# A change to a kernel

A Trainium2 kernel in raw Bass. Each change is traced through the code before it is run; then its result is given, and at the end why.

## The inputs

From the reference program:

~~~python
D_MODEL = 1024
BATCH = 1
SEQ = 1024
DEPTH = 1
DEC_BATCH = 8
DEC_SEQ = 1
PAST_LEN = 2048
PAGE_SIZE = 128
RW_HEADS = 8
RW_HEAD = 64
RW_WIDTH = RW_HEADS * RW_HEAD
DECAY_LORA = 64
AAA_LORA = 64
GATE_LORA = 128
RW_COLS = 3 * RW_WIDTH + DECAY_LORA + AAA_LORA + GATE_LORA
RW_GN_EPS = 1e-5 * RW_HEAD * RW_HEAD
DA_HEADS = 4
DA_QK = 64
DA_V = 2 * DA_QK
DA_QK_WIDTH = 2 * DA_HEADS * DA_QK
DA_V_WIDTH = DA_HEADS * DA_V
DA_COLS = 2 * DA_QK_WIDTH + DA_V_WIDTH
GATE_COLS = 2 * D_MODEL
IN_COLS = RW_COLS + DA_COLS + GATE_COLS
D_FF = 128 * ((8 * D_MODEL // 3 + 127) // 128)
ROPE_THETA = 10000.0
Q_BLOCK = 128
NORM_EPS = 1e-6
F32 = jnp.float32
kernel_name = "rwkv7_diffattn_macaron_hybrid_step"
~~~

The reference program's inputs, by name, type and shape:

~~~text
x_prompt: float32 [1, 1024, 1024]
x_sample: float32 [8, 1, 1024]
cache_k: float32 [1, 160, 128, 8, 64]
cache_v: float32 [1, 160, 128, 4, 128]
state_wkv: float32 [1, 8, 8, 64, 64]
state_shift: float32 [1, 8, 1792]
page_table: int32 [8, 16]
ffn1_norm: float32 [1, 1024]
ffn1_up: float32 [1, 1024, 5632]
ffn1_down: float32 [1, 2816, 1024]
mix_norm: float32 [1, 1024]
w_in: float32 [1, 1024, 5376]
gate_bias: float32 [1, 2048]
rw_mu: float32 [1, 1792]
rw_w0: float32 [1, 512]
rw_w2: float32 [1, 64, 512]
rw_a0: float32 [1, 512]
rw_a2: float32 [1, 64, 512]
rw_g2: float32 [1, 128, 512]
rw_k_k: float32 [1, 512]
rw_k_a: float32 [1, 512]
rw_r_k: float32 [1, 8, 64]
rw_ln_w: float32 [1, 512]
rw_ln_b: float32 [1, 512]
da_lq1: float32 [1, 64]
da_lk1: float32 [1, 64]
da_lq2: float32 [1, 64]
da_lk2: float32 [1, 64]
da_subln: float32 [1, 512]
w_proj_a: float32 [1, 512, 1024]
w_proj_b: float32 [1, 512, 1024]
w_out: float32 [1, 1024, 1024]
ffn2_norm: float32 [1, 1024]
ffn2_up: float32 [1, 1024, 5632]
ffn2_down: float32 [1, 2816, 1024]
final_norm: float32 [1024]
~~~

## The kernel

This version passes the check below. Parts that the changes do not touch are left out, as marked.

~~~python
import concourse.bass as bass
from concourse import mybir
from concourse.alu_op_type import AluOpType as ALU
from contextlib import ExitStack
import math
import numpy as np
F32 = mybir.dt.float32
F32R = mybir.dt.float32r
I32 = mybir.dt.int32
ACT = mybir.ActivationFunctionType
AX = mybir.AxisListType.X
ds = bass.ds
P = 128
D = 1024
KT = D // P
NP = 1024
NS = 8
NT = NP + NS
NCH = 3
CH = NT // NCH
# ... lines 21 to 23 left out
RW_COLS = 3 * RW + 256
ZT = RW_COLS // P
HP = 4
QT0, VT0, GT0 = ZT, ZT + 2 * HP, ZT + 3 * HP
GT = 2 * KT
C = 128
NC = NP // C
MID = C // 2
# ... lines 32 to 34 left out
EPS = 1e-6
GN_EPS = 1e-5 * 64 * 64
# ... lines 37 to 43 stand in the diff
ROW = {}
NROWS = 0
for _name, _n in PARAMS:
    ROW[_name] = NROWS
    NROWS += _n
# ... lines 49 to 57 stand in the diff
    CONST_AT[_name] = NCONST
    NCONST += _n
def shape_constants():
    table = np.zeros((P, NCONST), np.float32)
    r = np.arange(P)
    def put(name, a):
        table[:, CONST_AT[name]:CONST_AT[name] + a.shape[1]] = a
    put("ident", np.eye(P))
    put("ones", np.ones((P, P)))
    put("block_ones", (r[:, None] // 64 == r[None, :] // 64) * 1.0)
    put("top_ones", (r[:, None] < 64) * np.ones((P, P)))
    put("bottom_ones", (r[:, None] >= 64) * np.ones((P, P)))
# ... lines 70 to 78 stand in the diff
        half = 2 << l
        put(f"level{l}", ((s // (2 * half) == t // (2 * half)) & (s // half % 2 == 0) & (t // half % 2 == 1)) * 1.0)
# ... lines 81 to 99 left out
LINES = [
# ... lines 101 to 105 left out
    [("k_saved", 16 * HP), ("b_back", 16 * HP)], [("k_stored0", 16 * HP), ("kp_back", 16 * HP)],
# ... lines 107 to 136 stand in the diff
    "vector": ["w_split0", "w_split1", "psum_free0", "psum_free1"],
    "tensor": ["unit_done0", "unit_done1"],
}
class Events(dict):
# ... lines 141 to 153 left out
    def make(self, name):
        return self.ctx.enter_context(self.nc.semaphore("s_" + name))
# ... lines 156 to 158 left out
    def at(self, name, n):
        return self[name], n + self.base.get(name, 0)
def build(nc, A):
    ctx = ExitStack()
    with ctx:
        ev = Events(nc, ctx)
# ... lines 165 to 167 left out
        def at(name, cols, offset=None, dt=F32):
            if offset is None:
                offset = place[0]
                place[0] = (place[0] + cols * 4 + 31) // 32 * 32
            return nc.alloc_sbuf_tensor_at(name, [P, cols], dt, offset=offset)
# ... lines 173 to 177 left out
        def tiles(name, first, n, dt=F32):
# ... lines 179 to 194 left out
        span = at("mid_decay", HP * NC)[:, :].rearrange("p (h c) -> p h c", h=HP)
# ... lines 196 to 203 left out
        def K(name, n=None):
            width = n or dict(CONST_COLS)[name]
            first = CONST_AT[name]
            if first >= CONST_AT[LOOP_CONSTS]:
                first -= CONST_AT[LOOP_CONSTS]
                return masks[:, first:first + width]
            return const[:, first:first + width]
# ... lines 211 to 248 left out
        Rf, Kf, Vf = tiles("r_mix", 28, HP), tiles("k_new", 12, HP), tiles("v_mix", 36, HP)
        KKn = tiles("kk", 16, HP)
        Bf = tiles("b_vec", 20, HP)
        CUM = tiles("cum_y", 4, HP)
# ... lines 253 to 259 left out
        def work(n):
            for p in pools:
                if p[1] + n <= p[0].shape[1]:
# ... lines 263 to 279 stand in the diff
        dg = cols("row_diag", 8, 5 * 512).rearrange("p (v b j) -> p v b j", v=5, b=NS)
# ... lines 281 to 295 left out
        PS = ctx.enter_context(nc.psum_tensor("ps", [P, 8, 512], F32))
# ... lines 297 to 300 left out
        def ps4(bank, first=0, n=64):
            return PS[:, bank, first:first + HP * n].rearrange("p (h n) -> p h n", h=HP)
        def rows(name):
            src = A[name].rearrange("l h n -> l (h n)") if name == "rw_r_k" else A[name]
# ... lines 305 to 345 left out
        def bc(a, n):
# ... lines 347 to 352 stand in the diff
            return T[:, t % 2, 0:KT * n].rearrange("p (k n) -> p k n", k=KT)
        def settle(eng):
            if eng is nc.scalar:
                nc.scalar.activation(idle[:, 0:1], idle[:, 1:2], ACT.Copy)
            else:
                nc.gpsimd.tensor_tensor(idle[:, 2:3], idle[:, 1:2], idle[:, 1:2], ALU.add)
# ... lines 359 to 373 stand in the diff
        @block.sync
        def _(sp):
            def load_unit(s, c, src, nk=KT, second=None):
                sp.wait_ge(*ev.at(f"w_split{s}", c))
                h = HP
                sp.dma_start(stg[s][:, 0:h, :], src[:, 0:h]).then_inc(ev[f"w_loaded{s}"], 16)
# ... lines 380 to 456 left out
        def _(pool):
# ... lines 458 to 503 left out
                    nc.gpsimd.tensor_tensor(zm[:, 1:NP], z[:, 0:NP - 1], z[:, 1:NP], ALU.subtract).then_inc(ev["z_diff"], 1)
# ... lines 505 to 516 left out
                        nc.gpsimd.tensor_tensor(bh, bh, kkh, ALU.mult).then_inc(ev["b_made"], 1)
                        nc.gpsimd.tensor_tensor(kf[:, h, :], kf[:, h, :], fac, ALU.mult).then_inc(ev["kp_made"], 1)
# ... lines 519 to 534 left out
            pool.wait_ge(*ev.at("z_stored0", 16 * ring_before(ZT)))
            pool.wait_ge(*ev.at("z_stored1", 16 * ring_before(ZT + 1)))
            pool.wait_ge(*ev.at("z_rows_stored", 32))
            for dst, src, done in ((KKn, kk_save, "kk_back"), (Bf, b_save, "b_back"), (Kf, kp_save, "kp_back"),
# ... lines 539 to 574 stand in the diff
            pool.wait_ge(*ev.at("state_new", HP))
# ... lines 576 to 578 left out
            pool.wait_ge(*ev.at("ya_split", HP))
# ... lines 580 to 600 left out
        def _(act):
# ... lines 602 to 704 left out
            def side_move(i, k, kind, a, j):
                act.wait_ge(*ev.at("side_made", i + 1))
                src, third = PS[:, 6 + i % 2, :], slice(j * CH, (j + 1) * CH)
# ... lines 708 to 732 left out
                if kind == "back":
                    now = slice(3 * j * P, 3 * j * P + 3 * P if j < 2 else NT)
# ... lines 735 to 821 left out
            def decays(c):
                if c:
                    act.wait_ge(*ev.at("ck_rt", c))
                    act.wait_ge(*ev.at("cum_back1", 16))
                for h in range(HP):
                    last = sc.activation(Pb[:, h, :], CUMX[h][:, c, :], ACT.Exp, scale=LOGDECAY)
                last.then_inc(ev["ck_p"], 1)
                for h in range(HP):
                    last = sc.activation(Pinv[:, h, :], CUMX[h][:, c, 1:C + 1], ACT.Exp, scale=-LOGDECAY)
                last.then_inc(ev["ck_p"], 1)
# ... lines 832 to 858 stand in the diff
                act.wait_ge(*ev.at("y_var", h + 1))
                sc.activation(rstd, rstd, ACT.Sqrt).then_inc(ev["y_root"], 1)
                act.wait_ge(*ev.at("y_final", h + 1))
                sc.activation(YA[0][:, h, :], T[:, 0, :], ACT.Copy).then_inc(ev["ya_high"], 1)
# ... lines 863 to 888 left out
        def _(dve):
            ev.prime(dve, "vector")
            v = nc.vector
            def in_turn(instruction):
                dve.drain()
# ... lines 894 to 984 left out
            def rope(dst, u):
                s = u % 2
                for b in range(4):
                    src, to = slice(32 * b, 32 * b + 32), slice(32 * (b ^ 1), 32 * (b ^ 1) + 32)
# ... lines 989 to 1008 left out
                    in_turn(v.tensor_copy(vsam[:, h, :], T[:, s, NP:NT]).then_inc(ev["vsam_made"], 1))
# ... lines 1010 to 1019 left out
            def q_diag(b):
                if b:
                    dve.wait_ge(*ev.at("side_made", SIDE_AT["q", b - 1, 0]))
                in_turn(v.tensor_tensor(Qdg.rearrange("p (h n) -> p h n", h=HP), over_heads(K("ident")),
                                bc(qsam[:, :, b:b + 1], P), ALU.mult).then_inc(ev["q_diag"], 1))
# ... lines 1025 to 1033 left out
            def decay_sums(h):
                dve.wait_ge(*ev.at("side_moved", SIDE_AT["w", h, 2]))
                in_turn(v.tensor_copy(wsam[:, h, :], run[:, NP:NT]).then_inc(ev["wsam_made"], 1))
                for c in range(NC + 1):
                    now = run[:, max(0, c * C - MID):min(NP, c * C + MID)]
                    done = v.tensor_tensor_scan(now, K("ones", C if 0 < c < NC else MID), now, 0.0, ALU.mult, ALU.add)
# ... lines 1040 to 1060 left out
                in_turn(v.tensor_tensor(kkh, kkh, fac, ALU.mult).then_inc(ev["kk_made"], 1))
# ... lines 1062 to 1079 left out
                    in_turn(v.tensor_copy(zlast[:, :, m:m + 1], z[:, NP - 1:NT].unsqueeze(2)).then_inc(ev["z_last"], 1))
# ... lines 1081 to 1125 left out
                    in_turn(v.tensor_tensor(Wp, two[:, 0], two[:, 1], ALU.subtract).then_inc(ev["s_weights"], 1))
                    two = sexp.rearrange("p (n a) -> p a n", a=2)
                    in_turn(v.tensor_tensor(wself, two[:, 0], two[:, 1], ALU.subtract).then_inc(ev["s_weights"], 1))
# ... lines 1129 to 1141 left out
                in_turn(v.tensor_tensor(diag, diag, K("causal").unsqueeze(1).broadcast_to([P, 2, P]), ALU.add))
# ... lines 1143 to 1156 left out
                in_turn(v.scalar_tensor_tensor(p1, p1, inv[:, 0:1], p2, ALU.mult, ALU.subtract).then_inc(ev["w_ready"], 1))
                if qi >= 4:
                    dve.wait_ge(*ev.at("w_trans_hi", step + 1 - 4 * HP))
                    in_turn(v.tensor_copy(wT[s][:, 512:n], PS[:, 5, 0:n - 512]).then_inc(ev["w_hi_moved"], 1))
# ... lines 1161 to 1170 left out
            dve.wait_ge(*ev.at("o_sums", 1))
            in_turn(v.tensor_scalar(ch3(rmix[0:HP]), dense[0][0:HP], 1.0 / P, EPS, ALU.mult, ALU.add).then_inc(ev["o_mean"], 1))
# ... lines 1173 to 1211 stand in the diff
            dve.wait_ge(*ev.at("w_sample", 1))
            for h in range(HP):
                for n, vec in enumerate((KKn[:, h, NP:NT], wsam[:, h, :], Bf[:, h, NP:NT], Kf[:, h, NP:NT], Rf[:, h, NP:NT])):
                    in_turn(v.tensor_tensor(dg[:, n], K("ident_stack").unsqueeze(1).broadcast_to([P, NS, 64]),
                                    vec.unsqueeze(2).broadcast_to([P, NS, 64]), ALU.mult).then_inc(ev["row_diag"], 1))
# ... lines 1217 to 1233 left out
                in_turn(v.scalar_tensor_tensor(ch3(t0), dense[0], -1.0 / 64, ch3(y), ALU.mult, ALU.add).then_inc(ev["y_centred"], 1))
                dve.wait_ge(*ev.at("y_sq_sum", h + 1))
                in_turn(v.tensor_scalar(ch3(rstd), dense[1], 1.0 / 64, GN_EPS, ALU.mult, ALU.add).then_inc(ev["y_var"], 1))
# ... lines 1237 to 1245 left out
                in_turn(v.tensor_tensor(ch3(t0), ch3(t0), dense[1], ALU.mult).then_inc(ev["y_final"], 1))
                dve.wait_ge(*ev.at("ya_high", h + 1))
                in_turn(v.tensor_tensor(YA[1][:, h, :], t0, YA[0][:, h, :].bitcast(F32), ALU.subtract).then_inc(ev["ya_split"], 1))
# ... lines 1249 to 1268 left out
                    in_turn(v.tensor_tensor(ch3(T[:, 0, :]), ch3(ga), dense[0], ALU.mult).then_inc(ev["merge_a_free"], 1))
# ... lines 1270 to 1272 left out
                    in_turn(v.tensor_tensor(T[:, 0, :], T[:, 0, :], T[:, 1, :], ALU.add).then_inc(ev["merge_full"], 1))
# ... lines 1274 to 1302 left out
        def _(pe):
            ev.prime(pe, "tensor")
            mm = nc.tensor.matmul
# ... lines 1306 to 1361 left out
            nc.tensor.transpose(PS[:, 5, 0:NROWS], prow[0:NROWS, :], K("ident")[0:NROWS, 0:NROWS])
            nc.tensor.transpose(PS[:, 5, P:P + NS * ZT], srow[0:NS * ZT, :], K("ident")[0:NS * ZT, 0:NS * ZT])\
# ... lines 1364 to 1447 left out
                        last = nc.tensor.transpose(out[0:NS, h * P:(h + 1) * P], (vsam if a else ksam)[:, h, :], K("ident"))
# ... lines 1449 to 1457 left out
                    last = nc.tensor.transpose(out[0:9 * ZT, 0:P], flat(zlast), K("ident"))
# ... lines 1459 to 1554 left out
            for h in range(HP):
                pe.wait_ge(*ev.at("o_sq", h + 1))
                for j in range(NCH):
                    last = mm(dense[0][0:HP, j], osel[:, HP * h:HP * h + HP], osq[:, h, j * CH:(j + 1) * CH],
                              start=(h == 0), stop=(h == HP - 1))
# ... lines 1560 to 1656 stand in the diff
            last.then_inc(ev["wkv_trans"], 1)
            pe.wait_ge(*ev.at("ck_y_out", NC))
            pe.wait_ge(*ev.at("wkv_made", 1))
            for h in range(HP):
                pe.wait_ge(*ev.at("row_diag", 5 * h + 5))
# ... lines 1662 to 1718 left out
                    last = nc.tensor.transpose(PSf[0:n, b + k * P:b + (k + 1) * P], X[:, k, t * P:t * P + n], K("ident"))
# ... lines 1720 to 1730 left out
def kernel(**inputs):
# ... lines 1732 to 1737 left out
    for name in _INS:
        a = _np.ascontiguousarray(inputs[name])
        arrays["in_" + name] = a
        A[name] = nc.dram_tensor("in_" + name, a.shape, _mybir.dt.from_np(a.dtype), kind="ExternalInput").ap()
    for name, a in zip(("const_table", "const_rotary", "const_fresh"), shape_constants()):
        arrays[name] = _np.ascontiguousarray(a)
        A[name] = nc.dram_tensor(name, a.shape, F32, kind="ExternalInput").ap()
    for name, shape in _OUTS:
        A[name] = nc.dram_tensor("out_" + name, shape, F32, kind="ExternalOutput").ap()
# ... lines 1747 to 1749 left out
~~~

## The check

Each version is built for the chip and then run in the instruction-level simulator with its race detector on. The run must end, and the outputs must be finite and agree with the reference within bounds. A version can fail by a data race, a semaphore race, a deadlock, NaN or inf, wrong values, a read of memory that it has not written, or a refusal by the build. The simulator fills memory that was never written with NaN and refuses most reads of bytes that still belong to an earlier tile.

## Change 1, to the kernel above

~~~diff
--- before.py
+++ after.py
@@ -37,7 +37,7 @@
 LAM_INIT = 0.8 - 0.6 * math.exp(0.0)
 SCALE = 64 ** -0.5
 LOGDECAY = -math.exp(-0.5)
-LEVELS = 6
+LEVELS = 5
 PARAMS = [("ffn1_norm", 8), ("mix_norm", 8), ("ffn2_norm", 8), ("final_norm", 8), ("gate_bias", 16),
           ("rw_mu", ZT), ("rw_w0", 4), ("rw_a0", 4), ("rw_k_k", 4), ("rw_k_a", 4), ("rw_r_k", 4),
           ("rw_ln_w", 4), ("rw_ln_b", 4), ("da_subln", 4)]
@@ -49,9 +49,9 @@
 ROW["lambda"] = NROWS
 NROWS += 2
 CONST_COLS = [("ident", 128), ("ones", 128), ("block_ones", 128), ("top_ones", 128), ("bottom_ones", 128),
-              ("causal", 128), ("ident_stack", 64), ("strict_neg", 128), ("strict", 128), ("incl", 128),
-              ("pair_ts_neg", 128), ("pair_st", 128)] + [(f"level{l}", 128) for l in range(LEVELS)]
-LOOP_CONSTS = "strict_neg"
+              ("causal", 128), ("ident_stack", 64), ("strict", 128), ("incl", 128), ("strict_neg", 64),
+              ("pair_ts_neg", 64), ("pair_st", 64)] + [(f"level{l}", 64) for l in range(LEVELS)]
+LOOP_CONSTS = "strict"
 CONST_AT = {}
 NCONST = 0
 for _name, _n in CONST_COLS:
@@ -70,9 +70,10 @@
     put("causal", np.where(r[None, :] <= r[:, None], 0.0, -1e30))
     put("ident_stack", (r[:, None] % 64 == np.arange(64)[None, :]) * 1.0)
     s, t = r[:, None], r[None, :]
-    put("strict_neg", (s < t) * -1.0)
     put("strict", (s < t) * 1.0)
     put("incl", (s <= t) * 1.0)
+    s, t = s % 64, t[:, :64]
+    put("strict_neg", (s < t) * -1.0)
     put("pair_ts_neg", ((s // 2 == t // 2) & (s > t)) * -1.0)
     put("pair_st", ((s // 2 == t // 2) & (s < t)) * 1.0)
     for l in range(LEVELS):
@@ -107,30 +108,30 @@
     [("k_stored1", 16 * HP), ("r_back", 16 * HP)], [("row_stored", 32), ("v_back", 16 * HP)],
     [("pages_loaded", 16), ("masks_loaded", 16), ("x_back", 32)], [("z_rows_stored", 32), ("wkv_stored", 16)],
     [("state_stored", 16 * NS)],
-    [("x_moved0", 9), ("kv_moved0", 8), ("probs_made", 64), ("ck_t1_moved", 96), ("y_sq", HP)],
+    [("x_moved0", 9), ("kv_moved0", 8), ("probs_made", 64), ("ck_t1_moved", NC * LEVELS), ("y_sq", HP)],
     [("x_moved1", 9), ("kv_moved1", 8), ("w_lo_moved", 32), ("ck_p", 16), ("y_root", HP)],
     [("x_high", 9), ("side_moved", NSIDE), ("o_moved", 32), ("ck_tok_moved", 24), ("ya_high", HP)],
-    [("x_squared", 9), ("lam_exp", 1), ("z_act", 2), ("s_exp", 2), ("osum_moved", NS), ("ck_r_moved0", NC), ("yb_high", HP)],
-    [("rstd_moved", 3), ("kk_scaled", HP), ("o_sq", HP), ("ck_u_moved0", NC), ("merge_high", KT)],
-    [("kk_sq", HP), ("ck_y_out", NC), ("y_moved1", 4)], [("o_root", 1)],
+    [("x_squared", 9), ("lam_exp", 1), ("z_act", 2), ("s_exp", 2), ("osum_moved", NS), ("ck_r_moved", NC), ("yb_high", HP)],
+    [("rstd_moved", 3), ("kk_scaled", HP), ("o_sq", HP), ("ck_u_moved", 2 * NC), ("merge_high", KT)],
+    [("kk_sq", HP), ("ck_y_out", NC), ("y_moved1", 4)], [("o_root", 1), ("ck_lo_moved", NC)],
     [("tok_clear", 1), ("par_moved", 2), ("lam_prod", 1), ("x_scaled", 9), ("rope_done", 8), ("z_place", ZT), ("neg_max", 32),
-     ("ck_lt", 16), ("row_diag", 5 * HP), ("yb_full", HP), ("merge_full", KT), ("y_moved0", 5)],
-    [("x_low", 9), ("vsam_made", HP), ("z_last", ZT), ("w_ready", 32), ("ck_l_read", 16), ("state_new", HP), ("yb_split", HP),
+     ("ck_lt", NC), ("row_diag", 5 * HP), ("yb_full", HP), ("merge_full", KT), ("y_moved0", 5)],
+    [("x_low", 9), ("vsam_made", HP), ("z_last", ZT), ("w_ready", 32), ("ck_aka", NC), ("state_new", HP), ("yb_split", HP),
      ("merged", KT)],
     [("ksam_made", 1), ("s_self_prod", 1), ("s_max_part", 1), ("s_shifted", 2), ("s_sum_part", 1),
-     ("s_weights", 2), ("o_sample", NS), ("o_mean", 1), ("ck_x", 16), ("wkv_made", 1), ("y_centred", HP)],
-    [("q_diag", NS), ("w_hi_moved", 16), ("ck_ak", 16), ("y_var", HP)],
-    [("wsam_made", HP), ("ck_arb", 16), ("bonus_prod", HP)], [("run_made", HP), ("ck_x_level", 80), ("y_final", HP)],
-    [("kk_made", HP), ("ck_y_level", 96), ("ya_split", HP), ("merge_a_free", KT)], [("z_mixed", ZT), ("ck_r_moved1", NC)],
-    [("norm_inverse", HP), ("ck_u_moved1", NC)],
-    [("x_trans", 18), ("kv_trans", 16), ("scores_done", 32), ("ck_gram", 24), ("rows_made", HP), ("o_spread", HP), ("y_trans", 9)],
-    [("par_trans", 1), ("rstd_rows", 2), ("lam_sums", 1), ("s_sum", 1),
+     ("s_weights", 2), ("o_sample", NS), ("o_mean", 1), ("ck_x", NC), ("wkv_made", 1), ("y_centred", HP)],
+    [("q_diag", NS), ("w_hi_moved", 16), ("ck_akr", NC), ("y_var", HP)],
+    [("wsam_made", HP), ("ck_arb", NC), ("bonus_prod", HP)], [("run_made", HP), ("ck_x_level", NC * (LEVELS - 1)), ("y_final", HP)],
+    [("kk_made", HP), ("ck_y_level", NC * LEVELS), ("ya_split", HP), ("merge_a_free", KT)], [("z_mixed", ZT), ("ck_r_full", NC)],
+    [("norm_inverse", HP), ("ck_s", NC + 1)],
+    [("x_trans", 18), ("kv_trans", 16), ("scores_done", 32), ("ck_blocks", 2 * NC), ("rows_made", HP), ("o_spread", HP), ("y_trans", 9)],
+    [("par_trans", 1), ("rstd_rows", 2), ("lam_sums", 1), ("s_sum", 1), ("ck_dy", NC * LEVELS),
      ("o_sums", 1), ("wkv_trans", 1), ("y_sum", HP), ("tok_summed", 1)],
     [("side_made", NSIDE), ("w_trans_lo", 32), ("ck_tok", 24), ("y_sq_sum", HP)],
-    [("w_trans_hi", 16), ("ck_t1", 96), ("bonus_sum", HP)],
-    [("o_done", 32), ("ck_d", 96), ("g_made", HP), ("merge_a", KT)],
-    [("value_used", 32), ("ck_r", 16)], [("osum_trans", NS), ("ck_u", 16)],
-    [("z_diff", ZT), ("ck_mask", 96)], [("b_made", HP), ("ck_at", NC)], [("kp_made", HP), ("ck_bt", NC)],
+    [("w_trans_hi", 16), ("ck_t1", NC * LEVELS), ("bonus_sum", HP)],
+    [("o_done", 32), ("ck_dx", NC * (LEVELS - 1)), ("g_made", HP), ("merge_a", KT)],
+    [("value_used", 32), ("ck_r", NC)], [("osum_trans", NS), ("ck_u", 16)],
+    [("z_diff", ZT), ("ck_mask", NC * LEVELS)], [("b_made", HP), ("ck_at", NC)], [("kp_made", HP), ("ck_bt", NC)],
     [("s_max_all", 1), ("ck_kt", NC)],
 ]
 PRIMED = {
@@ -263,17 +264,18 @@
                     p[1] += n
                     return p[0][:, p[1] - n:p[1]]
             assert False, "the chunk loop's buffers are full"
-        def per_head(n, count):
-            return [work(HP * n).rearrange("p (h n) -> p h n", h=HP) for _ in range(count)]
-        LTs, btm, Xs, Ys, T1s, arbs = [per_head(C, 2) for _ in range(6)]
-        akx = [work(HP * 2 * C).rearrange("p (h a t) -> p h a t", h=HP, a=2) for _ in range(2)]
+        def per_head(n):
+            return work(HP * n).rearrange("p (h n) -> p h n", h=HP)
+        def both_heads(n):
+            return work(2 * HP * n).rearrange("p (x h n) -> p x h n", x=2, h=HP)
         ar = [work(HP * 2 * C).rearrange("p (h a t) -> p h a t", h=HP, a=2) for _ in range(2)]
-        bts, kts = [per_head(C, 2) for _ in range(2)]
-        vtok, ktok, btok = per_head(C, 3)
-        Pinv, = per_head(C, 1)
-        Pb, = per_head(C + 1, 1)
-        Rs, Us = [work(2 * HP * 64).rearrange("p (x h j) -> p x h j", x=2, h=HP) for _ in range(2)]
-        Ss = per_head(64, 2)
+        aka, akr, arb = [both_heads(C) for _ in range(3)]
+        Xs, Ys, btm = [[both_heads(64) for _ in range(2)] for _ in range(3)]
+        bts, kts = [[per_head(C) for _ in range(2)] for _ in range(2)]
+        LT, LO, T1s, Rs, Us = [both_heads(64) for _ in range(5)]
+        vtok, ktok, btok, Pinv = [per_head(C) for _ in range(4)]
+        Ss = [per_head(64) for _ in range(2)]
+        Pb = per_head(C + 1)
         cumx = cum.rearrange("p (c n) -> p c n", c=NC)
         CUMX = [CUM[:, h, :].rearrange("p (c n) -> p c n", c=NC) for h in range(HP)]
         St = at("state", 2 * KT * P, base)[:, :].rearrange("p (h b j) -> p h b j", h=HP, b=NS)
@@ -347,6 +349,10 @@
             return a.broadcast_to([a.shape[0], a.shape[1], n])
         def over_heads(a):
             return a.unsqueeze(1).broadcast_to([a.shape[0], HP, a.shape[1]])
+        def over_blocks(a):
+            return a.unsqueeze(1).broadcast_to([a.shape[0], 2 * HP, a.shape[1]])
+        def heads8(a):
+            return a.rearrange("p x h n -> p (x h) n")
         halves = (slice(0, 64), slice(64, 128))
         def turned(t):
             n = P if t < 8 else NS
@@ -359,15 +365,14 @@
             eng.drain()
         STEPS = 8 * HP
         FILL_STEP = [s for s in range(HP, STEPS) for _ in range(2 if s >= STEPS - HP else 1)]
-        def level(c, l, x):
-            return c * (2 * LEVELS) + (2 * l + x + 1)
-        L_PS, ABA_PS, ABR_PS = [[ps4(b + x, 0, C) for x in range(2)] for b in (0, 2, 0)]
-        AK_PS = [PS[:, 4 + 2 * x:6 + 2 * x, :].rearrange("p b (h n) -> p (b h) n", h=2) for x in range(2)]
-        T1_PS, DX_PS, DY_PS = [[ps4(b + x, 0, C) for x in range(2)] for b in (2, 4, 0)]
-        TOK_PS = [ps4(6, 0, C), ps4(7, 0, C), ps4(6, 0, C)]
-        R_PS, U_PS = [[ps4(b + x) for x in range(2)] for b in (6, 2)]
-        DS_PS = ps4(4)
-        Y_PS = [ps4(5, 0, C), ps4(0, 0, C)]
+        def level(c, l):
+            return c * LEVELS + l + 1
+        def by_head(bank):
+            return PS[:, bank, :].rearrange("p (x h n) -> p x h n", x=2, h=HP)
+        T1_PS, DX_PS, DY_PS, R_PS, U_PS, L_PS, ABA_PS, LO_PS = [by_head(b) for b in (0, 1, 2, 3, 4, 5, 6, 7)]
+        AKA_PS, AKR_PS, ABR_PS = [PS[:, b:b + 2, :].rearrange("p x (h n) -> p x h n", h=HP) for b in (5, 3, 5)]
+        TOK_PS = [ps4(7, 0, C), ps4(7, 0, C), ps4(3, 0, C)]
+        DS_PS, Y_PS = ps4(3), ps4(4, 0, C)
         VIEW_SC = SC.rearrange("p (b g m) -> p b g m", b=NS, g=PAGES)
         VIEW_W = Wp.rearrange("p (b g h) -> p b g h", b=NS, g=PAGES)
         block = ctx.enter_context(nc.Block())
@@ -539,36 +544,55 @@
                                    (Rf, r_save, "r_back"), (Vf, v_save, "v_back")):
                 for h in range(HP):
                     pool.dma_start(dst[:, h, :], src[h]).then_inc(ev[done], 16)
-            def products(c):
-                now = slice(c * C, (c + 1) * C)
+            def now(c):
+                return slice(c * C, (c + 1) * C)
+            def gram_sides(c):
                 pool.wait_ge(*ev.at("ck_p", 2 * c + 2))
                 if c >= 2:
+                    pool.wait_ge(*ev.at("ck_r", c - 1))
+                nc.gpsimd.tensor_tensor(ar[c % 2][:, :, 0, :], KKn[:, :, now(c)], Pb[:, :, 0:C], ALU.mult).then_inc(ev["ck_at"], 1)
+                nc.gpsimd.tensor_tensor(bts[c % 2], Bf[:, :, now(c)], Pinv, ALU.mult).then_inc(ev["ck_bt"], 1)
+            def keys(c):
+                nc.gpsimd.tensor_tensor(kts[c % 2], Kf[:, :, now(c)], Pinv, ALU.mult).then_inc(ev["ck_kt"], 1)
+            def queries(c):
+                if c >= 2:
                     pool.wait_ge(*ev.at("ck_y", c - 1))
-                nc.gpsimd.tensor_tensor(ar[c % 2][:, :, 0, :], KKn[:, :, now], Pb[:, :, 0:C], ALU.mult).then_inc(ev["ck_at"], 1)
-                nc.gpsimd.tensor_tensor(bts[c % 2], Bf[:, :, now], Pinv, ALU.mult).then_inc(ev["ck_bt"], 1)
-                nc.gpsimd.tensor_tensor(kts[c % 2], Kf[:, :, now], Pinv, ALU.mult).then_inc(ev["ck_kt"], 1)
-                nc.gpsimd.tensor_tensor(ar[c % 2][:, :, 1, :], Rf[:, :, now], Pb[:, :, 1:C + 1], ALU.mult).then_inc(ev["ck_rt"], 1)
+                nc.gpsimd.tensor_tensor(ar[c % 2][:, :, 1, :], Rf[:, :, now(c)], Pb[:, :, 1:C + 1], ALU.mult).then_inc(ev["ck_rt"], 1)
+            def mask(c, l):
+                n = c * LEVELS + l
+                if n >= 2:
+                    pool.wait_ge(*ev.at("ck_t1", n - 1))
+                nc.gpsimd.tensor_tensor(heads8(btm[n % 2]), heads8(LT), over_blocks(K(f"level{l}")), ALU.mult)\
+                    .then_inc(ev["ck_mask"], 1)
+            def first_masks(c):
+                pool.wait_ge(*ev.at("ck_lt", c + 1))
+                mask(c, 0)
+                if c >= 2:
+                    pool.wait_ge(*ev.at("ck_u", 2 * c - 2))
+                y = heads8(Ys[c % 2])
+                nc.gpsimd.tensor_tensor(y, heads8(LT), over_blocks(K("pair_st")), ALU.mult).then_inc(ev["ck_y_pair"], 1)
+                pool.wait_ge(*ev.at("ck_y_pair", c + 1))
+                nc.gpsimd.tensor_tensor(y, y, over_blocks(K("ident_stack")), ALU.add).then_inc(ev["ck_y_first"], 1)
+                mask(c, 1)
             for done in ("kk_back", "b_back", "kp_back", "r_back"):
                 pool.wait_ge(*ev.at(done, 16 * HP))
             pool.wait_ge(*ev.at("masks_loaded", 16))
             pool.wait_ge(*ev.at("o_sums", 1))
-            products(0)
+            gram_sides(0)
+            keys(0)
+            queries(0)
+            first_masks(0)
             for c in range(NC):
-                for l in range(LEVELS):
-                    for x in range(2):
-                        if l == 0:
-                            pool.wait_ge(*ev.at("ck_lt", 2 * c + x + 1))
-                        else:
-                            pool.wait_ge(*ev.at("ck_t1", level(c, l - 1, x)))
-                        nc.gpsimd.tensor_tensor(btm[x], LTs[x], over_heads(K(f"level{l}")), ALU.mult).then_inc(ev["ck_mask"], 1)
-                    if l == 0:
-                        for x in range(2):
-                            nc.gpsimd.tensor_tensor(Ys[x], LTs[x], over_heads(K("pair_st")), ALU.mult).then_inc(ev["ck_y_pair"], 1)
-                        for x in range(2):
-                            pool.wait_ge(*ev.at("ck_y_pair", 2 * c + x + 1))
-                            nc.gpsimd.tensor_tensor(Ys[x], Ys[x], over_heads(K("ident")), ALU.add).then_inc(ev["ck_y_first"], 1)
-                    if l == 2 and c + 1 < NC:
-                        products(c + 1)
+                if c + 1 < NC:
+                    gram_sides(c + 1)
+                mask(c, 2)
+                if c + 1 < NC:
+                    keys(c + 1)
+                mask(c, 3)
+                mask(c, 4)
+                if c + 1 < NC:
+                    queries(c + 1)
+                    first_masks(c + 1)
             pool.wait_ge(*ev.at("wkv_made", 1))
             pool.dma_start(A["wkv_prompt"][0, 0].rearrange("(h two) i j -> i h two j", two=2),
                            wfin[0:64].rearrange("i h (two j) -> i h two j", two=2)).then_inc(ev["wkv_stored"], 16)
@@ -832,27 +856,42 @@
             def move(c, k, dst):
                 act.wait_ge(*ev.at("ck_tok", 3 * c + k + 1))
                 sc.activation(dst, TOK_PS[k], ACT.Copy).then_inc(ev["ck_tok_moved"], 1)
+            def t1_move(c, l):
+                act.wait_ge(*ev.at("ck_t1", level(c, l)))
+                sc.activation(heads8(T1s), heads8(T1_PS), ACT.Copy).then_inc(ev["ck_t1_moved"], 1)
+            def solution(p, half):
+                act.wait_ge(*ev.at("ck_u", 2 * p + half + 1))
+                q = halves[half]
+                sc.activation(heads8(Us)[q], heads8(U_PS)[q], ACT.Copy, scale=-1.0).then_inc(ev["ck_u_moved"], 1)
             decays(0)
-            for c in range(NC):
-                move(c, 0, vtok)
-                for l in range(LEVELS):
-                    for x in range(2):
-                        act.wait_ge(*ev.at("ck_t1", level(c, l, x)))
-                        sc.activation(T1s[x], T1_PS[x], ACT.Copy).then_inc(ev["ck_t1_moved"], 1)
-                    if l == 0:
-                        move(c, 1, ktok)
-                    if l == 1:
-                        move(c, 2, btok)
-                        if c + 1 < NC:
-                            decays(c + 1)
-                act.wait_ge(*ev.at("ck_r", 2 * c + 1))
-                sc.activation(Rs[:, 0], R_PS[0], ACT.Copy).then_inc(ev["ck_r_moved0"], 1)
-                act.wait_ge(*ev.at("ck_u", 2 * c + 1))
-                sc.activation(Us[:, 0], U_PS[0], ACT.Copy, scale=-1.0).then_inc(ev["ck_u_moved0"], 1)
-                act.wait_ge(*ev.at("ck_y", c + 1))
-                for x in range(2):
-                    last = sc.activation(CUM[halves[x], :, c * C:(c + 1) * C], Y_PS[x][halves[x]], ACT.Copy)
-                last.then_inc(ev["ck_y_out"], 1)
+            decays(1)
+            for c in range(NC + 1):
+                p = c - 1
+                if c < NC:
+                    t1_move(c, 0)
+                if c:
+                    act.wait_ge(*ev.at("ck_r", p + 1))
+                    sc.activation(heads8(Rs), heads8(R_PS), ACT.Copy).then_inc(ev["ck_r_moved"], 1)
+                    solution(p, 0)
+                if c < NC:
+                    t1_move(c, 1)
+                    act.wait_ge(*ev.at("ck_lo", c + 1))
+                    sc.activation(heads8(LO)[halves[0]], heads8(LO_PS)[halves[0]], ACT.Copy).then_inc(ev["ck_lo_moved"], 1)
+                if c:
+                    solution(p, 1)
+                if c < NC:
+                    t1_move(c, 2)
+                if c:
+                    act.wait_ge(*ev.at("ck_y", p + 1))
+                    sc.activation(CUM[:, :, p * C:(p + 1) * C], Y_PS, ACT.Copy).then_inc(ev["ck_y_out"], 1)
+                if c < NC:
+                    t1_move(c, 3)
+                    move(c, 0, vtok)
+                    t1_move(c, 4)
+                    move(c, 1, ktok)
+                    move(c, 2, btok)
+                if c + 2 < NC:
+                    decays(c + 2)
             for h in range(HP):
                 act.wait_ge(*ev.at("y_centred", h + 1))
                 sc.activation(T[:, 1, :], T[:, 0, :], ACT.Square).then_inc(ev["y_sq"], 1)
@@ -1173,39 +1212,59 @@
             in_turn(v.memset(Ss[0], 0.0).then_inc(ev["ck_s"], 1))
             dve.wait_ge(*ev.at("ck_span", 1))
             dve.wait_ge(*ev.at("masks_loaded", 16))
-            eye = over_heads(K("ident"))
-            both = K("strict", 2 * C).rearrange("p (a t) -> p a t", a=2).unsqueeze(1).broadcast_to([P, HP, 2, C])
-            for c in range(NC):
-                dve.wait_ge(*ev.at("ck_gram", 3 * c + 1))
-                for x in range(2):
-                    in_turn(v.tensor_tensor(LTs[x], ABA_PS[x], over_heads(K("strict_neg")), ALU.mult).then_inc(ev["ck_lt"], 1))
-                for x in range(2):
-                    in_turn(v.tensor_tensor(Xs[x], L_PS[x], over_heads(K("pair_ts_neg")), ALU.mult).then_inc(ev["ck_l_read"], 1))
-                    in_turn(v.tensor_tensor(Xs[x], Xs[x], eye, ALU.add).then_inc(ev["ck_x"], 1))
-                dve.wait_ge(*ev.at("ck_gram", 3 * c + 2))
-                for x in range(2):
-                    in_turn(v.tensor_tensor(akx[x], AK_PS[x].rearrange("p h (a t) -> p h a t", a=2), both, ALU.mult)
-                            .then_inc(ev["ck_ak"], 1))
-                dve.wait_ge(*ev.at("ck_gram", 3 * c + 3))
-                for x in range(2):
-                    in_turn(v.tensor_tensor(arbs[x], ABR_PS[x], over_heads(K("incl")), ALU.mult).then_inc(ev["ck_arb"], 1))
-                for l in range(LEVELS):
-                    for x in range(2):
-                        dve.wait_ge(*ev.at("ck_d", level(c, l, x)))
-                        if l < LEVELS - 1:
-                            in_turn(v.tensor_tensor(Xs[x], Xs[x], DX_PS[x], ALU.add).then_inc(ev["ck_x_level"], 1))
-                        in_turn(v.tensor_tensor(Ys[x], Ys[x], DY_PS[x], ALU.add).then_inc(ev["ck_y_level"], 1))
-                dve.wait_ge(*ev.at("ck_r", 2 * c + 2))
-                in_turn(v.tensor_copy(Rs[:, 1], R_PS[1]).then_inc(ev["ck_r_moved1"], 1))
-                dve.wait_ge(*ev.at("ck_u", 2 * c + 2))
-                in_turn(v.tensor_scalar(Us[:, 1], U_PS[1], -1.0, None, ALU.mult).then_inc(ev["ck_u_moved1"], 1))
-                dve.wait_ge(*ev.at("ck_ds", c + 1))
-                new = Ss[(c + 1) % 2]
-                in_turn(v.tensor_tensor(new, Ss[c % 2], DS_PS, ALU.add))
-                in_turn(v.tensor_tensor(new, new, bc(span[:, :, c:c + 1], 64), ALU.mult).then_inc(ev["ck_s"], 1))
-                if c == 0:
+            def wide(name):
+                return K(name).unsqueeze(1).broadcast_to([P, 2 * HP, C])
+            def blocks(c):
+                x = heads8(Xs[c % 2])
+                dve.wait_ge(*ev.at("ck_blocks", 2 * c + 1))
+                if c:
+                    dve.wait_ge(*ev.at("ck_mask", level(c - 1, LEVELS - 1)))
+                in_turn(v.tensor_tensor(heads8(LT), heads8(ABA_PS), over_blocks(K("strict_neg")), ALU.mult).then_inc(ev["ck_lt"], 1))
+                dve.wait_ge(*ev.at("ck_blocks", 2 * c + 2))
+                in_turn(v.tensor_tensor(x, heads8(L_PS), over_blocks(K("pair_ts_neg")), ALU.mult))
+                in_turn(v.tensor_tensor(x, x, over_blocks(K("ident_stack")), ALU.add).then_inc(ev["ck_x"], 1))
+            def level_sums(c, l):
+                x, y = heads8(Xs[c % 2]), heads8(Ys[c % 2])
+                if l < LEVELS - 1:
+                    dve.wait_ge(*ev.at("ck_dx", c * (LEVELS - 1) + l + 1))
+                    in_turn(v.tensor_tensor(x, x, heads8(DX_PS), ALU.add).then_inc(ev["ck_x_level"], 1))
+                dve.wait_ge(*ev.at("ck_dy", level(c, l)))
+                in_turn(v.tensor_tensor(y, y, heads8(DY_PS), ALU.add).then_inc(ev["ck_y_level"], 1))
+            def full_side(p):
+                q = halves[1]
+                dve.wait_ge(*ev.at("ck_lu", p + 1))
+                in_turn(v.tensor_tensor(heads8(Rs)[q], heads8(Rs)[q], heads8(R_PS)[q], ALU.add).then_inc(ev["ck_r_full"], 1))
+            def next_state(p):
+                new = Ss[(p + 1) % 2]
+                dve.wait_ge(*ev.at("ck_ds", p + 1))
+                in_turn(v.tensor_tensor(new, Ss[p % 2], DS_PS, ALU.add))
+                in_turn(v.tensor_tensor(new, new, bc(span[:, :, p:p + 1], 64), ALU.mult).then_inc(ev["ck_s"], 1))
+            blocks(0)
+            for c in range(NC + 1):
+                p = c - 1
+                if c < NC:
+                    level_sums(c, 0)
+                    dve.wait_ge(*ev.at("ck_aka_made", c + 1))
+                    in_turn(v.tensor_tensor(heads8(aka), heads8(AKA_PS), wide("strict"), ALU.mult).then_inc(ev["ck_aka"], 1))
+                if c:
+                    full_side(p)
+                if c < NC:
+                    level_sums(c, 1)
+                    level_sums(c, 2)
+                if c:
+                    next_state(p)
+                else:
                     dve.wait_ge(*ev.at("o_root", 1))
                     in_turn(v.reciprocal(rmix[0:HP], rmix[0:HP]).then_inc(ev["o_rstd"], 1))
+                if c < NC:
+                    level_sums(c, 3)
+                    if c + 1 < NC:
+                        blocks(c + 1)
+                    dve.wait_ge(*ev.at("ck_akr_made", c + 1))
+                    in_turn(v.tensor_tensor(heads8(akr), heads8(AKR_PS), wide("incl"), ALU.mult).then_inc(ev["ck_akr"], 1))
+                    level_sums(c, 4)
+                    dve.wait_ge(*ev.at("ck_abr_made", c + 1))
+                    in_turn(v.tensor_tensor(heads8(arb), heads8(ABR_PS), wide("incl"), ALU.mult).then_inc(ev["ck_arb"], 1))
             dve.wait_ge(*ev.at("wkv_trans", 1))
             in_turn(v.tensor_copy(wfin[0:64], ps4(6, 0, P)[0:64]).then_inc(ev["wkv_made"], 1))
             dve.wait_ge(*ev.at("state_loaded", 16 * NS))
@@ -1560,97 +1619,173 @@
             last.then_inc(ev["o_sums"], 1)
             pe.wait_ge(*ev.at("o_mean", 1))
             pe.wait_ge(*ev.at("v_back", 16 * HP))
-            for c in range(NC):
+            SQUARES = [(0, 0), (1, 1), (0, 1), (1, 0)]
+            def blocks(c):
+                art, bt = ar[c % 2], bts[c % 2]
+                pe.wait_ge(*ev.at("ck_at", c + 1))
+                pe.wait_ge(*ev.at("ck_bt", c + 1))
+                if c:
+                    pe.wait_ge(*ev.at("ck_aka", c))
+                for h in range(HP):
+                    for x, t in SQUARES:
+                        q, s = halves[x], halves[t]
+                        last = mm(ABA_PS[s, x, h], bt[q, h, s], art[q, h, 0, s], start=True, stop=True)
+                last.then_inc(ev["ck_blocks"], 1)
+                for h in range(HP):
+                    for x, t in SQUARES:
+                        q, s = halves[x], halves[t]
+                        last = mm(L_PS[s, x, h], art[q, h, 0, s], bt[q, h, s], start=True, stop=True)
+                last.then_inc(ev["ck_blocks"], 1)
+            def lower_products(c, l):
+                m, x = btm[(c * LEVELS + l) % 2], Xs[c % 2]
+                pe.wait_ge(*ev.at("ck_mask", level(c, l)))
+                if l == 0:
+                    pe.wait_ge(*ev.at("ck_x", c + 1))
+                else:
+                    pe.wait_ge(*ev.at("ck_x_level", c * (LEVELS - 1) + l))
+                for a in range(2):
+                    for h in range(HP):
+                        for q in halves:
+                            last = mm(T1_PS[q, a, h], m[q, a, h], x[q, a, h], start=True, stop=True)
+                last.then_inc(ev["ck_t1"], 1)
+            def level_products(c, l):
+                y = Ys[c % 2]
+                pe.wait_ge(*ev.at("ck_t1_moved", level(c, l)))
+                if l == 0:
+                    pe.wait_ge(*ev.at("ck_y_first", c + 1))
+                if level(c, l) > 1:
+                    pe.wait_ge(*ev.at("ck_y_level", level(c, l) - 1))
+                if l < LEVELS - 1:
+                    for a in range(2):
+                        for h in range(HP):
+                            for q in halves:
+                                last = mm(DX_PS[q, a, h], y[q, a, h], T1s[q, a, h], start=True, stop=True)
+                    last.then_inc(ev["ck_dx"], 1)
+                for a in range(2):
+                    for h in range(HP):
+                        for q in halves:
+                            last = mm(DY_PS[q, a, h], T1s[q, a, h], y[q, a, h], start=True, stop=True)
+                last.then_inc(ev["ck_dy"], 1)
+            def grams(out, left, right, done):
+                for h in range(HP):
+                    for x, q in enumerate(halves):
+                        last = mm(out[:, x, h], left[q, h, :], right[q, h, :], start=True, stop=True)
+                last.then_inc(ev[done], 1)
+            def turn(c, k, src):
+                for h in range(HP):
+                    last = nc.tensor.transpose(TOK_PS[k][:, h], src[:, h], K("ident"))
+                last.then_inc(ev["ck_tok"], 1)
+            def right_side(p):
+                art, old = ar[p % 2], Ss[p % 2]
+                pe.wait_ge(*ev.at("ck_tok_moved", 3 * p + 3))
+                pe.wait_ge(*ev.at("ck_aka", p + 1))
+                pe.wait_ge(*ev.at("ck_s", p + 1))
+                for h in range(HP):
+                    for x, q in enumerate(halves):
+                        mm(R_PS[:, x, h], art[q, h, 0, :], old[q, h, :], start=(h == 0 and x == 0), stop=False)
+                for x in range(2):
+                    for h in range(HP):
+                        last = mm(R_PS[:, x, h], aka[:, x, h], vtok[:, h, halves[x]], start=False, stop=(h == HP - 1 and x == 1))
+                last.then_inc(ev["ck_r"], 1)
+            def solve(p, q):
+                y = Ys[p % 2]
+                for x in range(2):
+                    for h in range(HP):
+                        last = mm(U_PS[q, x, h], y[q, x, h], Rs[q, x, h], start=True, stop=True)
+                last.then_inc(ev["ck_u"], 1)
+            def state_change(p):
+                pe.wait_ge(*ev.at("ck_u_moved", 2 * p + 2))
+                for x, q in enumerate(halves):
+                    for h in range(HP):
+                        mm(DS_PS[q, h], ktok[:, h, q], vtok[:, h, q], start=True, stop=False)
+                        last = mm(DS_PS[q, h], btok[:, h, q], Us[:, x, h], start=False, stop=True)
+                last.then_inc(ev["ck_ds"], 1)
+            def outputs(p):
+                art, old = ar[p % 2], Ss[p % 2]
+                pe.wait_ge(*ev.at("ck_akr", p + 1))
+                pe.wait_ge(*ev.at("ck_arb", p + 1))
+                for h in range(HP):
+                    for x, q in enumerate(halves):
+                        mm(Y_PS[q, h], old[q, h, :], art[q, h, 1, :], start=(h == 0), stop=False)
+                for h in range(HP):
+                    for x, q in enumerate(halves):
+                        mm(Y_PS[q, h], vtok[:, h, q], akr[:, x, h], start=False, stop=False)
+                for h in range(HP):
+                    for x, q in enumerate(halves):
+                        last = mm(Y_PS[q, h], Us[:, x, h], arb[:, x, h], start=False, stop=(h == HP - 1))
+                last.then_inc(ev["ck_y"], 1)
+            blocks(0)
+            for c in range(NC + 1):
+                p, run_level = c - 1, c < NC
                 art, bt, kt = ar[c % 2], bts[c % 2], kts[c % 2]
-                now = slice(c * C, (c + 1) * C)
+                if run_level:
+                    lower_products(c, 0)
+                if c:
+                    right_side(p)
+                if run_level:
+                    level_products(c, 0)
+                if c:
+                    pe.wait_ge(*ev.at("ck_r_moved", p + 1))
+                    pe.wait_ge(*ev.at("ck_y_level", level(p, LEVELS - 1)))
+                    pe.wait_ge(*ev.at("ck_akr", p + 1))
+                    solve(p, halves[0])
+                if run_level:
+                    pe.wait_ge(*ev.at("ck_kt", c + 1))
+                    if c:
+                        pe.wait_ge(*ev.at("ck_arb", c))
+                    else:
+                        pe.wait_ge(*ev.at("ck_lt", 1))
+                    grams(AKA_PS, kt, art[:, :, 0, :], "ck_aka_made")
+                    lower_products(c, 1)
+                if c:
+                    pe.wait_ge(*ev.at("ck_u_moved", 2 * p + 1))
+                    pe.wait_ge(*ev.at("ck_lo_moved", p + 1))
+                    for x in range(2):
+                        for h in range(HP):
+                            last = mm(R_PS[halves[1], x, h], LO[halves[0], x, h], Us[halves[0], x, h], start=True, stop=True)
+                    last.then_inc(ev["ck_lu"], 1)
+                if run_level:
+                    if c:
+                        pe.wait_ge(*ev.at("ck_tok_moved", 3 * c))
+                    for h in range(HP):
+                        for x, q in enumerate(halves):
+                            last = mm(LO_PS[halves[0], x, h], bt[q, h, halves[0]], art[q, h, 0, halves[1]], start=True, stop=True)
+                    last.then_inc(ev["ck_lo"], 1)
+                    level_products(c, 1)
+                if c:
+                    pe.wait_ge(*ev.at("ck_r_full", p + 1))
+                    solve(p, halves[1])
+                if run_level:
+                    lower_products(c, 2)
+                if c:
+                    state_change(p)
+                if run_level:
+                    level_products(c, 2)
+                if c:
+                    outputs(p)
+                if not run_level:
+                    break
+                lower_products(c, 3)
+                if c + 1 < NC:
+                    blocks(c + 1)
+                level_products(c, 3)
+                pe.wait_ge(*ev.at("ck_lo_moved", c + 1))
+                turn(c, 0, Vf[:, :, c * C:(c + 1) * C])
+                pe.wait_ge(*ev.at("ck_rt", c + 1))
+                pe.wait_ge(*ev.at("ck_s", c + 1))
                 if c:
                     pe.wait_ge(*ev.at("ck_y_out", c))
-                pe.wait_ge(*ev.at("ck_at", c + 1))
-                pe.wait_ge(*ev.at("ck_bt", c + 1))
-                for h in range(HP):
-                    for x, q in enumerate(halves):
-                        mm(L_PS[x][:, h], art[q, h, 0, :], bt[q, h, :], start=True, stop=True)
-                for h in range(HP):
-                    for x, q in enumerate(halves):
-                        last = mm(ABA_PS[x][:, h], bt[q, h, :], art[q, h, 0, :], start=True, stop=True)
-                last.then_inc(ev["ck_gram"], 1)
-                pe.wait_ge(*ev.at("ck_kt", c + 1))
-                pe.wait_ge(*ev.at("ck_rt", c + 1))
-                pe.wait_ge(*ev.at("ck_s", c + 1))
-                for h in range(HP):
-                    for x, q in enumerate(halves):
-                        last = mm(AK_PS[x][:, h], kt[q, h, :], art[q, h].rearrange("p a t -> p (a t)"), start=True, stop=True)
-                last.then_inc(ev["ck_gram"], 1)
-                pe.wait_ge(*ev.at("ck_l_read", 2 * c + 2))
-                for h in range(HP):
-                    for x, q in enumerate(halves):
-                        last = mm(ABR_PS[x][:, h], bt[q, h, :], art[q, h, 1, :], start=True, stop=True)
-                last.then_inc(ev["ck_gram"], 1)
-                def turn(k, src):
-                    for h in range(HP):
-                        last = nc.tensor.transpose(TOK_PS[k][:, h], src[:, h], K("ident"))
-                    last.then_inc(ev["ck_tok"], 1)
-                pe.wait_ge(*ev.at("ck_ak", 2 * c + 2))
-                turn(0, Vf[:, :, now])
-                for l in range(LEVELS):
-                    for x in range(2):
-                        pe.wait_ge(*ev.at("ck_mask", level(c, l, x)))
-                        if l == 0:
-                            pe.wait_ge(*ev.at("ck_x", 2 * c + x + 1))
-                        else:
-                            pe.wait_ge(*ev.at("ck_x_level", c * (2 * LEVELS - 2) + 2 * (l - 1) + x + 1))
-                        for h in range(HP):
-                            last = mm(T1_PS[x][:, h], btm[x][:, h], Xs[x][:, h], start=True, stop=True)
-                        last.then_inc(ev["ck_t1"], 1)
-                    if l == 0:
-                        turn(1, kt)
-                    if l == 1:
-                        pe.wait_ge(*ev.at("ck_tok_moved", 3 * c + 1))
-                        turn(2, bt)
-                    for x in range(2):
-                        pe.wait_ge(*ev.at("ck_t1_moved", level(c, l, x)))
-                        if l == 0:
-                            pe.wait_ge(*ev.at("ck_y_first", 2 * c + x + 1))
-                            pe.wait_ge(*ev.at("ck_arb", 2 * c + x + 1))
-                        else:
-                            pe.wait_ge(*ev.at("ck_y_level", level(c, l - 1, x)))
-                        if l < LEVELS - 1:
-                            for h in range(HP):
-                                mm(DX_PS[x][:, h], Ys[x][:, h], T1s[x][:, h], start=True, stop=True)
-                        for h in range(HP):
-                            last = mm(DY_PS[x][:, h], T1s[x][:, h], Ys[x][:, h], start=True, stop=True)
-                        last.then_inc(ev["ck_d"], 1)
-                old = Ss[c % 2]
-                pe.wait_ge(*ev.at("ck_tok_moved", 3 * c + 3))
-                for h in range(HP):
-                    for x, q in enumerate(halves):
-                        mm(R_PS[x][:, h], art[q, h, 0, :], old[q, h, :], start=(h == 0), stop=False)
-                for x in range(2):
-                    for h in range(HP):
-                        last = mm(R_PS[x][:, h], akx[x][:, h, 0, :], vtok[:, h, x * 64:(x + 1) * 64], start=False, stop=(h == HP - 1))
-                    last.then_inc(ev["ck_r"], 1)
-                for x in range(2):
-                    pe.wait_ge(*ev.at("ck_y_level", level(c, LEVELS - 1, x)))
-                    pe.wait_ge(*ev.at(f"ck_r_moved{x}", c + 1))
-                    for h in range(HP):
-                        last = mm(U_PS[x][:, h], Ys[x][:, h], Rs[:, x, h, :], start=True, stop=True)
-                    last.then_inc(ev["ck_u"], 1)
-                for x, q in enumerate(halves):
-                    pe.wait_ge(*ev.at(f"ck_u_moved{x}", c + 1))
-                    for h in range(HP):
-                        mm(DS_PS[q, h], ktok[:, h, q], vtok[:, h, q], start=True, stop=False)
-                        last = mm(DS_PS[q, h], btok[:, h, q], Us[:, x, h, :], start=False, stop=True)
-                last.then_inc(ev["ck_ds"], 1)
-                for h in range(HP):
-                    for x, q in enumerate(halves):
-                        mm(Y_PS[x][q, h], old[q, h, :], art[q, h, 1, :], start=(h == 0), stop=False)
-                for h in range(HP):
-                    for x, q in enumerate(halves):
-                        mm(Y_PS[x][q, h], vtok[:, h, q], akx[x][:, h, 1, :], start=False, stop=False)
-                for h in range(HP):
-                    for x, q in enumerate(halves):
-                        last = mm(Y_PS[x][q, h], Us[:, x, h, :], arbs[x][:, h], start=False, stop=(h == HP - 1))
-                last.then_inc(ev["ck_y"], 1)
+                grams(AKR_PS, kt, art[:, :, 1, :], "ck_akr_made")
+                lower_products(c, 4)
+                pe.wait_ge(*ev.at("ck_tok_moved", 3 * c + 1))
+                turn(c, 1, kt)
+                level_products(c, 4)
+                pe.wait_ge(*ev.at("ck_akr", c + 1))
+                turn(c, 2, bt)
+                if c + 1 < NC:
+                    pe.wait_ge(*ev.at("ck_x", c + 2))
+                    pe.wait_ge(*ev.at("ck_lt", c + 2))
+                grams(ABR_PS, bt, art[:, :, 1, :], "ck_abr_made")
             pe.wait_ge(*ev.at("ck_s", NC + 1))
             for h in range(HP):
                 last = nc.tensor.transpose(ps4(6, 0, P)[0:64, h], Ss[NC % 2][:, h], K("ident"))
~~~

### Trace

1. The diff, hunk by hunk.
- `LEVELS` goes from 6 to 5.
- `CONST_COLS` is reordered. `strict_neg`, `pair_ts_neg`, `pair_st` and the levels narrow to 64 columns, and `LOOP_CONSTS` becomes `"strict"`.
- `shape_constants` folds `s` modulo 64 and cuts `t` to 64 columns for the narrow tables.
- `LINES` changes counts and adds `ck_lo_moved`, `ck_dy`, `ck_dx`, `ck_blocks`, `ck_aka`, `ck_akr`, `ck_r_full` and `ck_s`.
- The work buffers are rebuilt with `both_heads` and `per_head`.
- The helpers `over_blocks` and `heads8` are added.
- The PSUM map becomes `by_head` on banks 0 to 7, with pairs at 5 and 3.
- The GpSimd, ScalarE, VectorE and TensorE bodies of the chunk loop are rewritten.

2. Constants. `K` subtracts `CONST_AT["strict"]` for names from `strict` on. `ident_stack` stays ahead of it, so it comes from `const`. The masks total 128+128+64·3+64·5 = 768 columns, against 11·128 + the sixth level's share, that is 5·128+6·128 = 1408 before. Level l uses `half = 2 << l`, so l = 4 gives half 32 and a 64 block. That is the last merge inside a 64 block. `wide("strict")` broadcasts [P,128] to [P,8,128], which fits `heads8(aka)`. These shapes agree.

3. Space. Old columns: six pairs 6144, `akx` 2048, `ar` 2048, `bts`/`kts` 2048, three token tiles 1536, `Pinv` 512, `Pb` 516, `Rs`/`Us` 1024, `Ss` 512, which is 16388. New columns: `ar` 2048, `aka`/`akr`/`arb` 3072, `Xs`/`Ys`/`btm` 3072, `bts`/`kts` 2048, five `both_heads(64)` 2560, four `per_head(C)` 2048, `Ss` 512, `Pb` 516, which is 15876. The total shrinks by 512. The pool sizes are left out, so the first-fit packing cannot be formed.

4. Event counts on ScalarE and VectorE. ScalarE: `t1_move` runs 8·5 = 40 times, equal to `NC * LEVELS`. `ck_r_moved` gives 8, `ck_u_moved` 16, `ck_lo_moved` 8, `ck_tok_moved` 24 and `ck_p` 16. VectorE: `ck_lt`, `ck_x`, `ck_aka`, `ck_akr`, `ck_arb` and `ck_r_full` give 8 each. `ck_x_level` gives 8·4 = 32 and `ck_y_level` 40. `ck_s` gives the memset plus 8, which is `NC + 1`. All totals match.

5. Event counts on TensorE and GpSimd. `ck_blocks` gets two per chunk, 16. `ck_t1` gets 40, `ck_dx` 32, `ck_dy` 40, `ck_r` 8, `ck_u` 16 and `ck_tok` 24. GpSimd `ck_mask` gets levels 0 and 1 in `first_masks` and 2, 3, 4 in the loop, 40 in all. The totals match, so the remaining question is order within each line.

6. How a line is used: `at` returns `self[name], n + self.base.get(name, 0)`. The code that fills `base` is left out. The printed lines show what it must be: names in one line are phases of one counter, each with its count, and a later name's threshold lies above the earlier names' totals. For example `("o_mean", 1), ("ck_x", NC)` lists `o_mean` first, and `o_mean` is incremented before the chunk loop. Does every changed line list its phases in the order in which the engine increments them?

7. VectorE and ScalarE lines. `[("o_root", 1), ("ck_lo_moved", NC)]`: VectorE waits for `o_root` in its first trip. No printed ScalarE line from `decays` onward increments it, so it stands in an omitted part; the listed order fits a position before the loop. `[("norm_inverse", HP), ("ck_s", NC + 1)]`: `ck_s` first rises at the `Ss[0]` memset, after the mixing work named by `norm_inverse`. `("run_made", HP), ("ck_x_level", ...), ("y_final", HP)` is in order as well.

8. TensorE lines. `("scores_done", 32), ("ck_blocks", 2 * NC), ("rows_made", HP)`: scores precede the loop and the row products follow it. `("side_made", NSIDE), ..., ("ck_tok", 24), ("y_sq_sum", HP)` keeps its old order. The second line now reads `("par_trans", 1), ("rstd_rows", 2), ("lam_sums", 1), ("s_sum", 1), ("ck_dy", NC * LEVELS), ("o_sums", 1), ("wkv_trans", 1), ...`. Is `ck_dy` really incremented before `o_sums`?

9. TensorE's program order. The loop over `osel` ends with `last.then_inc(ev["o_sums"], 1)`. Next come `pe.wait_ge(*ev.at("o_mean", 1))`, the wait on `v_back`, the new helpers, `blocks(0)` and the loop. The first `last.then_inc(ev["ck_dy"], 1)` is in `level_products(0, 0)`, far after `o_sums`. The listed order is therefore the reverse of the issue order.

10. Values. The phases before `ck_dy` sum to 1+2+1+1 = 5. `ck_dy` takes 6 to 45, and `o_sums` has base 45, so `at("o_sums", 1)` waits for 46. When TensorE has completed the `osel` matmuls it raises the counter from 5 to 6. In the old line `o_sums` followed `s_sum` directly, so its threshold was 6 and this same increment met it.

11. Who waits. VectorE runs `dve.wait_ge(*ev.at("o_sums", 1))` before the `tensor_scalar` that increments `o_mean`. It waits for 46 while the counter is 6. TensorE is at `pe.wait_ge(*ev.at("o_mean", 1))`, and only that VectorE instruction supplies `o_mean`. GpSimd also waits on `o_sums` before `gram_sides(0)`, so `ck_at` and `ck_bt` never rise. ScalarE may run `decays(0)` and `decays(1)`... `decays(1)` waits for `ck_rt` 1, which GpSimd gives only after the same wait.

12. Can anything lift the counter from 6 to 46? The 40 increments of `ck_dy` come from TensorE after its wait on `o_mean`. The later phases `wkv_trans`, `y_sum` and `tok_summed` are TensorE's too, behind the loop. `PRIMED["tensor"]` lists only `unit_done0` and `unit_done1`. Nothing else feeds this counter, so the cycle VectorE → TensorE → VectorE closes on every schedule.

13. Remaining places, briefly. `decays(1)` before the loop needs `ck_rt` 1, which `queries(0)` would give, and `cum_back1`; it makes no cycle by itself. `blocks` writes one bank from both row halves: (1,1) then (0,1) both land on partitions 64 to 127 of `ABA_PS`. In `right_side`, both `q` halves write all partitions of bank 3. The Trainium skill's PSUM page warns that two TensorE writes from different row tiles into one bank × quadrant can raise the collision error, and the old `R_PS` and `L_PS` used a bank per `x`. This is a possible bank conflict on the chip, but it lies behind the wait on `o_mean`, so it is never issued.

14. Weighing. The misordered phase of `ck_dy` is certain and is met before the first instruction of the new TensorE loop. The row-tile writes come only later and are only possible faults. A packing refusal cannot be shown and the sum shrinks. The forecast is that the engines stop with VectorE waiting for `o_sums` at 46 against 6 and TensorE waiting for `o_mean`: a deadlock.

Verdict before the run: it deadlocks (chance of passing: 4 in 100).

### Result

The version deadlocked.

~~~text
DeadlockException: Deadlock detected!
simulate(): machine quiescent with 7 timeline(s) still parked — deadlock:
  Core 0: PE waits for DVE, DVE waits for PE.
  The program has branches, so an instruction said to be still to come may never run.
  Core 0: PE is stuck at I-15553 (EventSemaphore, just before kernel.py:1632): s_ksam_made (Sem128) is 16 and must be >= 17. DVE I-8496 (TensorScalarPtr, kernel.py:1211) would add 1, but DVE is stuck at it; 13 more instructions would add to it.
  Core 0: DVE is stuck at I-8496 (TensorScalarPtr, kernel.py:1211): s_par_trans (Sem136) is 6 and must be >= 46. PE I-15638 (Matmult, kernel.py:1667) would add 1, but comes 83 instructions after I-15553, where PE is stuck; 45 more instructions would add to it.
  Core 0: SP is stuck at I-4166 (EventSemaphore, just before kernel.py:446): s_par_trans (Sem136) is 6 and must be >= 47. PE I-15638 (Matmult, kernel.py:1667) would add 1, but comes 83 instructions after I-15553, where PE is stuck; 45 more instructions would add to it.
  Core 0: PL is stuck at I-4718 (EventSemaphore, just before kernel.py:553): s_par_trans (Sem136) is 6 and must be >= 46. PE I-15638 (Matmult, kernel.py:1667) would add 1, but comes 83 instructions after I-15553, where PE is stuck; 45 more instructions would add to it.
  Core 0: ACT is stuck at I-5904 (Activation, kernel.py:842): s_ksam_made (Sem128) is 16 and must be >= 17. DVE I-8496 (TensorScalarPtr, kernel.py:1211) would add 1, but DVE is stuck at it; 13 more instructions would add to it.
~~~

## Why change 1 failed

Another version passed the same check. Against the failing version (the hunks that bear on the fault; 9 others are left out):

~~~diff
--- before.py
+++ after.py
@@ -124,9 +124,9 @@
     [("wsam_made", HP), ("ck_arb", NC), ("bonus_prod", HP)], [("run_made", HP), ("ck_x_level", NC * (LEVELS - 1)), ("y_final", HP)],
     [("kk_made", HP), ("ck_y_level", NC * LEVELS), ("ya_split", HP), ("merge_a_free", KT)], [("z_mixed", ZT), ("ck_r_full", NC)],
     [("norm_inverse", HP), ("ck_s", NC + 1)],
-    [("x_trans", 18), ("kv_trans", 16), ("scores_done", 32), ("ck_blocks", 2 * NC), ("rows_made", HP), ("o_spread", HP), ("y_trans", 9)],
-    [("par_trans", 1), ("rstd_rows", 2), ("lam_sums", 1), ("s_sum", 1), ("ck_dy", NC * LEVELS),
-     ("o_sums", 1), ("wkv_trans", 1), ("y_sum", HP), ("tok_summed", 1)],
+    [("x_trans", 18), ("kv_trans", 16), ("scores_done", 32), ("ck_blocks", NC), ("rows_made", HP), ("o_spread", HP), ("y_trans", 9)],
+    [("par_trans", 1), ("rstd_rows", 2), ("lam_sums", 1), ("s_sum", 1),
+     ("o_sums", 1), ("ck_dy", NC * LEVELS), ("wkv_trans", 1), ("y_sum", HP), ("tok_summed", 1)],
     [("side_made", NSIDE), ("w_trans_lo", 32), ("ck_tok", 24), ("y_sq_sum", HP)],
     [("w_trans_hi", 16), ("ck_t1", NC * LEVELS), ("bonus_sum", HP)],
     [("o_done", 32), ("ck_dx", NC * (LEVELS - 1)), ("g_made", HP), ("merge_a", KT)],
@@ -369,7 +371,10 @@
             return c * LEVELS + l + 1
         def by_head(bank):
             return PS[:, bank, :].rearrange("p (x h n) -> p x h n", x=2, h=HP)
-        T1_PS, DX_PS, DY_PS, R_PS, U_PS, L_PS, ABA_PS, LO_PS = [by_head(b) for b in (0, 1, 2, 3, 4, 5, 6, 7)]
+        def two_banks(bank, first):
+            return PS[:, bank:bank + 2, first:first + HP * 64].rearrange("p x (h n) -> p x h n", h=HP)
+        T1_PS, DX_PS, DY_PS, U_PS = [by_head(b) for b in (0, 1, 2, 7)]
+        R_PS, LO_PS, L_PS, ABA_PS = [two_banks(b, n) for b, n in ((3, 0), (3, 256), (5, 0), (5, 256))]
         AKA_PS, AKR_PS, ABR_PS = [PS[:, b:b + 2, :].rearrange("p x (h n) -> p x h n", h=HP) for b in (5, 3, 5)]
         TOK_PS = [ps4(7, 0, C), ps4(7, 0, C), ps4(3, 0, C)]
         DS_PS, Y_PS = ps4(3), ps4(4, 0, C)
~~~

The message shows a cycle between DVE and PE. The code's rule is that names in one `LINES` entry are phases of one semaphore, so they must stand in increment order. The change placed `("ck_dy", NC * LEVELS)` before `("o_sums", 1)`.

The earlier phases total 1+2+1+1 = 5 and `ck_dy` adds 40. `ev.at("o_sums", 1)` therefore waits for 46. PE raises `o_sums` before its chunk loop, which brings `s_par_trans` to 6.

DVE I-8496, which makes `o_mean`, waits for 46. PE I-15553 waits for `o_mean`: `s_ksam_made` is 16, the sum 1+1+1+2+1+2+8, and must be 17. The first `ck_dy` increment, I-15638, comes 83 instructions behind that wait. Pool waits for 46 as well, and ACT I-5904 waits for `o_mean`. SP waits for 47, which is the `wkv_trans` threshold.

The repair's line `("o_sums", 1), ("ck_dy", NC * LEVELS)` gives `o_sums` threshold 6 and starts `ck_dy` above it. That cures the fault.

A chip would hang too, though this was not run. By the code, only instructions behind the PE wait can raise the counter from 6.

The trace in hindsight. The forecast was right. Steps 9 to 12 decided it, and their 6, 46 and cycle match the message.

Step 2 is false in "11·128 + the sixth level's share": 11·128 alone is 1408.

Step 11 is false in "ScalarE may run `decays(0)`". ACT is stuck earlier, at I-5904, on the `o_mean` threshold 17; the line is left out.

Step 6 inferred the left-out `base` code, and 46 confirms it. Step 7 guessed where `o_root` stands; the result does not name it.

Step 13's row-tile doubt stays open, since that code was never reached. It missed `LO_PS`, which both row halves write in bank 7. The passing version splits `R_PS`, `LO_PS`, `L_PS` and `ABA_PS` over two banks by `x`.

To carry over. When several event names share one semaphore through cumulative bases, check for each name added or moved that the list order is the order in which the engine increments them. Matching totals do not show this.
